# A change to a kernel

A Trainium2 kernel in raw Bass. Each change is traced through the code before it is run; then its result is given, and at the end why.

## The inputs

From the reference program:

~~~python
D_MODEL = 2048
BATCH = 1
SEQ = 512
DEPTH = 1
CHUNK = 64
Q_BLOCK = 128
ROPE_THETA = 10000.0
EPS = 1e-6
MIX_WIDTH = D_MODEL
HEAD_DIM = 128
A_WIDTH = MIX_WIDTH // 2
B_WIDTH = MIX_WIDTH - A_WIDTH
A_HEADS = A_WIDTH // HEAD_DIM
B_HEADS = B_WIDTH // HEAD_DIM
IDX_HEADS = 16
IDX_DIM = 64
TOPK_MAX = 256
SPLITS = (A_WIDTH, A_WIDTH, A_WIDTH, A_WIDTH, IDX_HEADS * IDX_DIM, IDX_DIM, IDX_HEADS,
          B_WIDTH, B_WIDTH, B_WIDTH, B_WIDTH)
N_IN = sum(SPLITS)
DEPTH_2 = 2
SB_HEADS = 8
SB_HEAD_DIM = 128
SB_WIDTH = SB_HEADS * SB_HEAD_DIM
POOL_WINDOWS = (2, 4, 8, 16)
POOL_GROUPS = len(POOL_WINDOWS)
POOL_WIDTH = D_MODEL - SB_WIDTH
POOL_GROUP_DIM = POOL_WIDTH // POOL_GROUPS
MIX_WIDTH_2 = SB_WIDTH + POOL_WIDTH
EVEN_IN = 4 * SB_WIDTH + 2 * POOL_WIDTH
BLOCK_Q = 128
RWKV_HEAD_DIM = 64
RWKV_HEADS = D_MODEL // RWKV_HEAD_DIM
DECAY_LORA = 96
ICLR_LORA = 96
GN_EPS = 64e-5
L2_EPS = 1e-12
LN_EPS = 1e-5
DEEPNORM_ALPHA = (2 * DEPTH_2) ** 0.25
def setup_inputs(seed=0):
    out = dict(first_inputs(seed))
    for name, value in second_inputs(seed + 1).items():
        if name != "x":
            out[name + "_2"] = value
    return out
def setup_inputs(seed=0):
    import zlib
    import numpy as np
    out = dict(_drawn_inputs(seed))
    spreads = {}
    factors = {'ada_b': 4.129,
     'norm_g': 8.0,
     'q_norm_g': 8.0,
     'k_norm_g': 8.0,
     'idx_k_norm_g': 8.0,
     'hgrn_lb_logits': 8.0,
     'hgrn_norm_g': 8.0,
     'ev_pool_scale_2': 4.14,
     'od_w1_2': 8.0,
     'od_w2_2': 8.0,
     'od_a0_2': 8.0,
     'od_k_k_2': 36.091,
     'od_k_a_2': 6.318,
     'od_gn_w_2': 6.85,
     'od_gn_b_2': 25.707}
    for name, (base, spread) in spreads.items():
        noise = np.random.default_rng([zlib.crc32(name.encode()), seed]).standard_normal(out[name].shape)
        drawn = base * np.exp(spread * noise) if base else spread * noise
        out[name] = jnp.asarray(drawn.astype(out[name].dtype))
    for name, factor in factors.items():
        out[name] = (out[name] * factor).astype(out[name].dtype)
    return out
~~~

## The kernel

This version passes the check below. Parts that the changes do not touch are left out, as marked.

~~~python
import math
from contextlib import ExitStack
import numpy as np
import concourse.bass as bass
from concourse import mybir
F32 = mybir.dt.float32
F32R = mybir.dt.float32r
I32 = mybir.dt.int32
ACT = mybir.ActivationFunctionType
ALU = mybir.AluOpType
AX = mybir.AxisListType
P = 128
SEQ = 512
D = 2048
KT = D // P
# ... lines 16 to 18 left out
SLOTS = 4
SKT = KT // SLOTS
GC = 512
HEADS = 8
HD = 128
IDX_HEADS, IDX_DIM, N_SEL = 16, 64, 128
# ... lines 25 to 31 left out
ALPHA = 4.0 ** 0.25
ATT_SCALE = HD ** -0.5
IDX_SCALE = IDX_DIM ** -0.5
# ... lines 35 to 40 left out
G_ATT = G_QI + 2
G_HG = G_ATT + HEADS
G_OUT1 = G_HG + HEADS
G_EVA = G_OUT1 + 4
G_POOL = G_EVA + HEADS
G_OUT2 = G_POOL + 4
G_LORA = G_OUT2 + 4
G_RW = G_LORA + 1
G_OUT3 = G_RW + 16
# ... lines 50 to 72 left out
CAUSAL = sum(ROW_W)
def wait(eng, sem, value):
    if not isinstance(value, int) or value > 0:
        eng.wait_ge(sem, value)
def tile(buf, i):
    return buf[:, bass.ds(i * SEQ, SEQ)]
def build(nc, xT, positions, cols_d, mats_d, causal_i_d, rows_d, band_d, wpool_d, lora_d, lora1_d, kw_d, ada_d, gate_d, w_d, out):
    ctx = ExitStack()
    with ctx:
        def sb(name, shape, dt=F32):
            return ctx.enter_context(nc.sbuf_tensor(name, shape, dt))
        def sem(name):
            return ctx.enter_context(nc.semaphore(name))
# ... lines 86 to 90 left out
        WS = sb("WS", [P, (2 * KT + 4 * SKT) * SEQ])
# ... lines 92 to 94 left out
        XH = placed("XH", [P, KT * SEQ], 0)
        XL = placed("XL", [P, KT * SEQ], KT * SEQ)
        WH = [placed(f"WH{r}", [P, SKT, GC], (2 * KT + SKT * r) * SEQ) for r in range(2)]
        WL = [placed(f"WL{r}", [P, SKT, GC], (2 * KT + SKT * (2 + r)) * SEQ) for r in range(2)]
        X = sb("X", [P, KT * SEQ])
        RAW = [sb(f"RAW{r}", [P, SKT * GC]) for r in range(2)]
        NWK = 18
        WK = sb("WK", [P, NWK * SEQ])
        TBL = sb("TBL", [P, CAUSAL + 4 * SEQ])
        COL = sb("COL", [P, NCOLS])
        MOD = sb("MOD", [P, 48])
# ... lines 106 to 110 left out
        SC = sb("SC", [P, 8])
        OMU = sb("OMU", [P, 6 * KT])
        GATE = [sb(f"GATE{r}", [P, SEQ]) for r in range(2)]
        PJ = ctx.enter_context(nc.psum_tensor("PJ", [P, 4, SEQ], F32))
        AB = ctx.enter_context(nc.psum_tensor("AB", [P, 4, SEQ], F32))
        def mat(name):
            i = MATS.index(name)
            return MAT[:, i * P:(i + 1) * P]
        def col(name, i=0):
            return COL[:, bass.ds(COLS[name] + i, 1)]
        def wk(i, n=1):
            return WK[:, i * SEQ:(i + n) * SEQ]
        MASK = TBL[:, 0:CAUSAL]
        COS = TBL[:, CAUSAL:CAUSAL + SEQ]
        SIN = TBL[:, CAUSAL + SEQ:CAUSAL + 2 * SEQ]
# ... lines 126 to 147 left out
        wl_ready = sem("wl_ready")
        slot_done = sem("slot_done")
        evac_a = sem("evac_a")
        evac_d = sem("evac_d")
        src_ready = sem("src_ready")
        xh_ready = sem("xh_ready")
        xl_ready = sem("xl_ready")
        x_back = sem("x_back")
        side_in = [sem(f"side_in{r}") for r in range(2)]
        S = {}
        def s(name):
# ... lines 159 to 165 stand in the diff
        ada_sum = lambda b: WS[:, b * SEQ:(b + 1) * SEQ]
        ada_row = lambda b: WS[0:1, (2 + b) * SEQ:(3 + b) * SEQ]
        SILU = SMALL[:, 48:64]
        ADA_PE = SKT - 1
        def ada_pe(pe, cg, b, squares=False):
# ... lines 171 to 181 left out
                    nc.tensor.matmul(AB[:, 0, :], mat("mean2048"), wk(16 + kt % 2), start=kt == 0,
                                     stop=kt == KT - 1).then_inc(x_sq_used, 1)
# ... lines 184 to 186 left out
            nc.tensor.matmul(AB[0:1, 2 + b, :], SC[:, 3:4], ada_sum(b), start=False, stop=True).then_inc(row_sum, 1)
# ... lines 188 to 193 left out
        def ada_act(act, cg, b):
            act.wait_ge(row_sum, cg + 1)
            wait(act, row_used, cg - 1)
            nc.scalar.activation(ada_row(b), AB[0:1, 2 + b, :], ACT.Copy).then_inc(row_out, 1)
        def ada_dve(dve, cg, b):
            wait(dve, row_sum, cg - 1)
            for k in range(SLOTS):
# ... lines 201 to 203 left out
                w, c = WK[:, (SKT * k + ADA_PE) * SEQ:SKT * (k + 1) * SEQ], SILU[:, SKT * k + ADA_PE:SKT * (k + 1)]
                if k == 0:
                    nc.vector.tensor_scalar(ada_sum(b), w, c, None, ALU.mult).then_inc(ada_added, 1)
                else:
                    nc.vector.scalar_tensor_tensor(ada_sum(b), w, c, ada_sum(b), ALU.mult,
# ... lines 209 to 236 stand in the diff
                steps(4)
        def act_split(act, G, k, w=GC):
            g = SLOTS * G + k
            wait(act, raw_in[k % 2], 16 * (2 * G + k // 2 + 1))
            wait(act, slot_done, g - 1)
            nc.scalar.activation(WH[k % 2][:, :, 0:w], narrow(RAW[k % 2], w), ACT.Copy).then_inc(wh_ready, 1)
        def dve_split(dve, G, k, w=GC):
            g = SLOTS * G + k
            wait(dve, wh_ready, g + 1)
            nc.vector.tensor_tensor(WL[k % 2][:, :, 0:w], narrow(RAW[k % 2], w),
                                    WH[k % 2][:, :, 0:w].bitcast(F32), ALU.subtract).then_inc(wl_ready, 1)
        s("lora_scaled")
        def dve_lora_split(dve, G, k):
# ... lines 250 to 256 left out
            nc.vector.tensor_tensor(raw[:, :, 0:2 * LORA], raw[:, :, 0:2 * LORA], raw[:, :, 2 * LORA:4 * LORA],
                                    ALU.subtract).then_inc(s("lora_scaled"), 1)
            dve_split(dve, G, k, 4 * LORA)
        def act_kw_split(act, G, k):
            act_split(act, G, k, KW_W)
        def dve_kw_split(dve, G, k):
            dve_split(dve, G, k, KW_W)
# ... lines 264 to 270 stand in the diff
                elif k and not last:
# ... lines 272 to 278 stand in the diff
                steps(4)
            if not last:
# ... lines 281 to 287 stand in the diff
                elif k and not last:
# ... lines 289 to 295 stand in the diff
                steps(4)
            if not last:
                next_split(dve, G + 1, 1)
            if pre is not None:
                pre()
        def act_refill(act, e, src, G, tiles=range(KT)):
            for kt in tiles:
                wait(act, src_ready, KT * e + kt + 1)
                if kt % SKT == 0:
                    wait(act, slot_done, SLOTS * (G - 1) + kt // SKT + 1)
                nc.scalar.activation(tile(XH, kt), src(kt), ACT.Copy).then_inc(xh_ready, 1)
        def dve_refill(dve, e, src, tiles=range(KT)):
            for kt in tiles:
                wait(dve, xh_ready, KT * e + kt + 1)
                nc.vector.tensor_tensor(tile(XL, kt), src(kt), tile(XH, kt).bitcast(F32),
                                        ALU.subtract).then_inc(xl_ready, 1)
        def evac_act_plain(n0, n1, scale0=1.0):
            def f():
                if scale0 != 1.0:
                    nc.scalar.activation(wk(0), PJ[:, 0, :], ACT.Copy, scale=scale0)
                    nc.scalar.activation(wk(1), PJ[:, 1, :], ACT.Copy).then_inc(evac_a, 1)
                else:
                    nc.scalar.activation(WK[:, n0 * SEQ:n1 * SEQ].rearrange("p (b n) -> p b n", n=SEQ),
                                         PJ[:, n0:n1, :], ACT.Copy).then_inc(evac_a, 1)
            return f
        def evac_dve_plain(n0, n1):
            def f():
                nc.vector.tensor_copy(WK[:, n0 * SEQ:n1 * SEQ].rearrange("p (b n) -> p b n", n=SEQ),
                                      PJ[:, n0:n1, :]).then_inc(evac_d, 1)
# ... lines 325 to 329 left out
        def att_pe(pe, h, k):
            if k == 0:
                wait(pe, s("at_sq"), h + 1)
                wait(pe, s("mix_done"), h)
                for j in range(2):
# ... lines 335 to 344 stand in the diff
                    m = nc.tensor.matmul(AB[:, b, 0:ROW_W[b]], wk(4)[:, b * P:(b + 1) * P], wk(5)[:, 0:ROW_W[b]],
                                         start=True, stop=True)
                m.then_inc(s("at_scores"), 1)
            elif k == 3:
# ... lines 349 to 363 left out
        def att_act(act, h, k):
            if k == 0:
                wait(act, s("at_stat"), h + 1)
                nc.scalar.activation(wk(6, 2).rearrange("p (b n) -> p b n", n=SEQ), AB[:, 0:2, :], ACT.Sqrt,
                                     bias=SC[:, 0:1]).then_inc(s("at_sd"), 1)
# ... lines 369 to 375 left out
            elif k == 3:
                wait(act, s("at_pt_t"), h + 1)
                nc.scalar.activation(wk(13), AB[:, 0, :], ACT.Copy)
                nc.scalar.activation(wk(14)[:, P:SEQ], AB[:, 1, P:SEQ], ACT.Copy).then_inc(s("at_pt_a"), 1)
        def att_act_pre(act, h, G):
            nc.scalar.drain()
            nc.scalar.activation(wk(4, 2), wk(0, 2), ACT.Square).then_inc(s("at_sq"), 1)
            wait(act, evac_d, G + 1)
            wait(act, s("mix_done"), h)
            nc.scalar.activation(wk(8), wk(3), ACT.Silu).then_inc(s("at_gs"), 1)
        def att_dve(dve, h, k):
            if k == 0:
                wait(dve, s("at_stat"), h + 1)
                nc.vector.tensor_copy(wk(9), AB[:, 2, :])
                wait(dve, s("at_sd"), h + 1)
# ... lines 391 to 403 stand in the diff
                wait(dve, s("at_scores"), h + 1)
                for b in range(TB):
                    nc.vector.tensor_tensor(WK[:, 10 * SEQ + ROW_O[b]:10 * SEQ + ROW_O[b] + ROW_W[b]],
                                            AB[:, b, 0:ROW_W[b]], MASK[:, ROW_O[b]:ROW_O[b] + ROW_W[b]], ALU.add)
# ... lines 408 to 425 left out
            else:
# ... lines 427 to 429 left out
                nc.vector.tensor_tensor(tile(X, h), AB[:, 0, :], wk(8), ALU.mult).then_inc(s("mix_done"), 1)
# ... lines 431 to 434 left out
        def gate_pool(pool, n, last=False):
            by_tile = lambda a: a.rearrange("p (j n) -> p j n", j=SKT)
# ... lines 437 to 495 left out
                nc.vector.tensor_tensor(wk(9), wk(8), wk(6), ALU.add).then_inc(ix("key"), 1)
        def qi_pe(pe, u, k):
# ... lines 498 to 505 left out
            elif k == 1:
                wait(pe, ix("roped"), u + 1)
                n = 0
                for hh in range(8):
                    lo = (hh % 2) * IDX_DIM
# ... lines 511 to 518 left out
        def qi_act(act, u, k):
            if k == 1:
                for n in range(32):
# ... lines 522 to 524 left out
                    nc.scalar.activation(wk(13 + n % 2)[:, 0:ROW_W[b]], AB[:, n % 4, 0:ROW_W[b]], ACT.Relu,
                                         scale=IDX_SCALE).then_inc(ix("relu"), 1)
# ... lines 527 to 533 left out
                nc.vector.tensor_tensor(wk(0, 4), wk(0, 4), wk(4, 4), ALU.add).then_inc(ix("roped"), 1)
# ... lines 535 to 633 left out
            nc.vector.tensor_tensor(wk(13), wk(4), wk(13), ALU.mult).then_inc(hg("scaled"), 1)
# ... lines 635 to 674 left out
        def hg_act(act, h, k):
            if k == 0:
                hg_act_decays(act, h)
            elif k == 1:
                wait(act, hg("tok"), h + 1)
                nc.scalar.activation(wk(8), AB[:, 1, :], ACT.Copy).then_inc(hg("kl"), 1)
            elif k == 3:
                wait(act, hg("o"), h + 1)
                nc.scalar.activation(wk(10), AB[:, 3, :], ACT.Copy)
                nc.scalar.activation(wk(11), AB[:, 3, :], ACT.Square).then_inc(hg("sq"), 1)
            elif k == 4:
                wait(act, hg("ms"), h + 1)
                nc.scalar.activation(wk(12), AB[:, 0, :], ACT.Sqrt, bias=SC[:, 0:1]).then_inc(hg("sd"), 1)
        def hg_dve(dve, h, k):
# ... lines 689 to 717 left out
            elif k == 4:
                wait(dve, hg("sd"), h + 1)
                nc.vector.reciprocal(wk(12), wk(12))
                dve.drain()
                nc.vector.scalar_tensor_tensor(wk(10), wk(10), col("hg"), wk(12), ALU.mult, ALU.mult)
# ... lines 723 to 730 stand in the diff
            def f():
                wait(act, s("res_added"), g)
                for j in (2, 3):
                    scale = MOD[:, bass.ds(32 + n + j, 1)] if gate else 1.0
                    m = nc.scalar.activation(wk(14 + j), bank[:, j, :], ACT.Copy, scale=scale)
                m.then_inc(evac_a, 1)
            return f
        def out_dve(dve, g, n, kind, bank, G):
            def f():
                if kind == 3:
                    wait(dve, x_back, 64)
                else:
                    wait(dve, s("res_in"), 16 * g + 16)
                for j in range(4):
                    if j == 2:
                        wait(dve, evac_a, G + 1)
                    y = bank[:, j, :] if j < 2 else wk(14 + j)
                    x = tile(X, n + j)
                    if kind == 1:
                        if j < 2:
                            m = nc.vector.scalar_tensor_tensor(x, y, MOD[:, bass.ds(32 + n + j, 1)], wk(j), ALU.mult,
                                                               ALU.add)
                        else:
                            m = nc.vector.tensor_tensor(x, y, wk(j), ALU.add)
                    else:
                        m = nc.vector.scalar_tensor_tensor(x, x if kind == 3 else wk(j), ALPHA, y, ALU.mult, ALU.add)
                    if j == 1:
                        m.then_inc(evac_d, 1)
                if kind == 1:
                    dve.drain().then_inc(s("res_added"), 1)
                else:
                    dve.drain().then_inc(s("res_added"), 1)
# ... lines 763 to 800 stand in the diff
        PK = lambda i, kb: WK[:, i * SEQ + COL_O[kb]:i * SEQ + COL_O[kb] + COL_W[kb]]
        BASE = 2 * HEADS
        def sb_act_pre(act, h, G):
            wait(act, evac_d, G + 1)
# ... lines 805 to 942 left out
        def mix_act(act, e, k, G):
            for kt in range(SKT * k, SKT * (k + 1)):
                wait(act, xl_ready, KT * e + kt - 7)
                nc.scalar.activation(wk(4 + kt % 8), tile(X, kt), ACT.Identity, bias=ZERO,
                                     scale=OMU[:, bass.ds(KT * (e - 3) + kt, 1)]).then_inc(s("mix_scaled"), 1)
# ... lines 948 to 975 left out
        def ws(i, n=1):
            buf, first = ((WS, 0) if i < 48 else (X, 48) if i < 64 else (RAW[0], 64) if i < 68 else (TBL, 66))
            return buf[:, (i - first) * SEQ:(i - first + n) * SEQ]
        rows = lambda f: slice(f * CH, (f + 1) * CH)
        bank = lambda i: PJ[:, i, :] if i < 4 else AB[:, i - 4, :]
# ... lines 981 to 1391 left out
        def dve_out(dve, t):
            dve.wait_ge(wv("hop"), 7 * t + 7)
            dve.wait_ge(wv("oa_sb"), t + 1)
            V(ws(T_O(t))[:, CH:], ws(T_O(t))[:, CH:], bank(0)[:, CH:], ALU.add).then_inc(wv("o"), 1)
# ... lines 1396 to 1441 left out
        def _(sp):
# ... lines 1443 to 1493 left out
            def w_load_last(k):
                wait(sp, wl_ready, SLOTS * G_OUT3 + k - 1)
                sp.dma_start(RAW[k % 2][:, :], w_d[G_OUT3 - G_QI - 1, k]).then_inc(raw_in[k % 2], 16)
# ... lines 1497 to 1506 left out
            for kt in range(KT):
                sp.wait_ge(s("ln_out"), KT + kt + 1)
                sp.dma_start(out[kt], tile(X, kt)).then_inc(s("out_stored"), 16)
            sp.wait_ge(s("out_stored"), 16 * KT)
        @block.gpsimd
        def _(pool):
            pool.wait_ge(ix("roped"), 2)
# ... lines 1514 to 1521 left out
            for g in range(4):
                wait(pool, s("res_added"), g)
                src = xT.rearrange("(k p) n -> p k n", p=P)
                pool.dma_start(blocks4(wk(0, 4)), src[:, 4 * g:4 * g + 4, :]).then_inc(s("res_in"), 16)
                pool.wait_ge(s("res_added"), g + 1)
                pool.dma_start(x1_d[4 * g:4 * g + 4].rearrange("k p n -> p k n"),
                               blocks4(X[:, 4 * g * SEQ:4 * (g + 1) * SEQ])).then_inc(s("res_stored"), 16)
# ... lines 1529 to 1532 left out
            pool.wait_ge(s("res_stored"), 64)
            for g in range(4):
# ... lines 1535 to 1540 stand in the diff
                               blocks4(X[:, 4 * g * SEQ:4 * (g + 1) * SEQ])).then_inc(s("res_stored"), 16)
            for n in range(16):
                m, g = n // 4, n % 4
                pool.wait_ge(evac_a, G_RW + n + 1)
                pool.wait_ge(evac_d, G_RW + n + 1)
# ... lines 1546 to 1548 left out
            pool.wait_ge(wl_ready, SLOTS * G_OUT3)
            pool.wait_ge(slot_done, SLOTS * G_OUT3)
            pool.dma_start(RSET, rows_d[:, 0:SEQ]).then_inc(s("reset_in"), 16)
            nc.gpsimd.memset(YT(0), 0.0)
            nc.gpsimd.memset(ws(T_F, 2), 0.0)
            nc.gpsimd.memset(ws(T_N5, 2), 0.0)
# ... lines 1555 to 1560 stand in the diff
            pe.wait_ge(ones_set, 1)
            for cg in range(6):
                if cg == 1:
                    pe.wait_ge(consts_in, 48)
                ada_pe(pe, cg, cg % 2, squares=1 <= cg <= 4)
            with pe.Fori(3, ADA_GROUPS // 2) as i:
# ... lines 1567 to 1575 left out
            pe_group(pe, G_HG, steps=lambda k: att_pe(pe, HEADS - 1, k))
            with pe.Fori(1, HEADS) as h:
                pe_group(pe, G_HG + h, steps=lambda k: hg_pe(pe, h - 1, k))
            def pe_out(G0, refill, steps=None):
                pe_group(pe, G0, refill=refill, bank=PJ, ago=1, steps=steps)
                pe_group(pe, G0 + 1, bank=AB, ago=1)
# ... lines 1582 to 1587 stand in the diff
            pe_out(G_OUT1, 1, last_hg_pe)
            pe_group(pe, G_EVA, refill=2)
            with pe.Fori(1, HEADS) as h:
                pe_group(pe, G_EVA + h, steps=lambda k: sb_pe(pe, h - 1, k))
            pe_group(pe, G_POOL, steps=lambda k: sb_pe(pe, HEADS - 1, k))
            with pe.Fori(1, 4) as g:
# ... lines 1594 to 1601 stand in the diff
                    pe_group(pe, G_RW + 4 * m + g, refill=5 + m if g == 0 else None, bank=(PJ, AB)[g % 2], ago=1)
            pe.wait_ge(evac_a, G_OUT3)
# ... lines 1604 to 1611 stand in the diff
            nc.scalar.activation(SILU, COL[:, COLS["c"]:COLS["c"] + KT], ACT.Silu).then_inc(silu_c, 1)
            ada_act(act, 0, 0)
            for kt in range(KT):
# ... lines 1615 to 1617 left out
                nc.scalar.activation(wk(16 + kt % 2), tile(X, kt), ACT.Square).then_inc(x_sq, 1)
# ... lines 1619 to 1625 left out
            nc.scalar.activation(wk(16), AB[:, 0, :], ACT.Sqrt, bias=SC[:, 0:1]).then_inc(x_sd, 1)
# ... lines 1627 to 1639 left out
            act_group(act, G_ATT, evac_act_plain(0, 2), steps=lambda k: qi_act(act, 1, k),
                      pre=lambda: att_act_pre(act, 0, G_ATT))
            with act.Fori(1, HEADS) as h:
                act_group(act, G_ATT + h, evac_act_plain(0, 2), steps=lambda k: att_act(act, h - 1, k),
                          pre=lambda: att_act_pre(act, h, G_ATT + h))
            act_group(act, G_HG, evac_act_plain(0, 2), steps=lambda k: att_act(act, HEADS - 1, k),
                      pre=lambda: hg_act_pre(act, 0, G_HG))
            with act.Fori(1, HEADS) as h:
                act_group(act, G_HG + h, evac_act_plain(0, 2), steps=lambda k: hg_act(act, h - 1, k),
                          pre=lambda: hg_act_pre(act, h, G_HG + h))
# ... lines 1650 to 1655 left out
            def act_out(G0, done, gate, next_split=act_split):
                with act.Fori(0, 1) as i:
                    for j, bank in enumerate((PJ, AB)):
                        act_group(act, G0 + 2 * i + j, out_act(act, done + 2 * i + j, 8 * i + 4 * j, gate, bank))
                for j, bank in enumerate((PJ, AB)):
                    act_group(act, G0 + 2 + j, out_act(act, done + 2 + j, 8 + 4 * j, gate, bank),
                              next_split=next_split if j else act_split)
# ... lines 1663 to 1666 left out
            with act.Fori(1, HEADS) as h:
                act_group(act, G_EVA + h, evac_act_plain(0, 2, ATT_SCALE), steps=lambda k: sb_act(act, h - 1, k),
                          pre=lambda: sb_act_pre(act, h, G_EVA + h))
            act_group(act, G_POOL, evac_act_plain(0, 2), steps=lambda k: sb_act(act, HEADS - 1, k),
                      pre=lambda: pool_act_pre(act, 0, G_POOL))
            with act.Fori(1, 4) as g:
                act_group(act, G_POOL + g, evac_act_plain(0, 2), steps=lambda k: pool_act(act, g - 1, k),
                          pre=lambda: pool_act_pre(act, g, G_POOL + g))
# ... lines 1675 to 1684 stand in the diff
            nc.scalar.activation(TW[0:LORA], TW[0:LORA], ACT.Tanh)
            with act.Fori(0, 3) as m:
                for g in range(4):
                    act_group(act, G_RW + 4 * m + g, rw_act(act, 4 * m + g, (PJ, AB)[g % 2]),
                              steps=(lambda k: k < SLOTS and mix_act(act, 6 + m, k, G_RW + 4 * m + 4)) if g == 3
                              else None)
            for g in range(4):
                act_group(act, G_RW + 12 + g, rw_act(act, 12 + g, (PJ, AB)[g % 2]), last=g == 3)
            for t in range(-4, PAIRS):
                wv_act(act, t)
            act.wait_ge(wv("done"), PAIRS)
# ... lines 1696 to 1706 stand in the diff
            nc.vector.memset(SC[:, 0:1], RMS_EPS)
            nc.vector.memset(SC[:, 1:2], LN_EPS)
            nc.vector.memset(SC[:, 2:3], GN_EPS)
            nc.vector.memset(SC[:, 3:4], 1.0).then_inc(ones_set, 1)
            nc.vector.memset(SC[:, 4:5], 0.5 * 20 * math.log(2))
            nc.vector.memset(SC[:, 5:6], 0.0)
# ... lines 1713 to 1767 left out
            for k in range(SLOTS):
                tiles = range(SKT * k, SKT * (k + 1))
# ... lines 1770 to 1784 left out
            dve_group(dve, G_HG, evac_dve_plain(2, 4), steps=lambda k: att_dve(dve, HEADS - 1, k),
                      pre=lambda: hg_dve_pre(dve, 0))
            with dve.Fori(1, HEADS) as h:
                dve_group(dve, G_HG + h, evac_dve_plain(2, 4), steps=lambda k: hg_dve(dve, h - 1, k),
                          pre=lambda: hg_dve_pre(dve, h))
            dve.drain().then_inc(src_ready, KT - 1)
# ... lines 1791 to 1796 left out
            def dve_out(G0, done, kind, next_split=dve_split):
                with dve.Fori(0, 1) as i:
                    for j, bank in enumerate((PJ, AB)):
                        G = G0 + 2 * i + j
                        dve_group(dve, G, out_dve(dve, done + 2 * i + j, 8 * i + 4 * j, kind, bank, G))
                for j, bank in enumerate((PJ, AB)):
                    G = G0 + 2 + j
                    dve_group(dve, G, out_dve(dve, done + 2 + j, 8 + 4 * j, kind, bank, G),
                              next_split=next_split if j else dve_split)
            dve.drain().then_inc(src_ready, 1)
            dve_refill(dve, 1, lambda kt: tile(X, kt), range(KT - SKT, KT))
            dve_out(G_OUT1, 0, 1)
            dve.drain().then_inc(src_ready, KT)
# ... lines 1810 to 1813 left out
            dve_group(dve, G_POOL, evac_dve_plain(2, 4), steps=lambda k: sb_dve(dve, HEADS - 1, k))
            with dve.Fori(1, 4) as g:
                dve_group(dve, G_POOL + g, evac_dve_plain(2, 4), steps=lambda k: pool_dve(dve, g - 1, k))
            for k in range(5):
                pool_dve(dve, 3, k)
            dve.drain().then_inc(src_ready, KT)
# ... lines 1820 to 1831 stand in the diff
                for g in range(4):
                    dve_group(dve, G_RW + 4 * m + g, rw_dve(dve, 4 * m + g, (PJ, AB)[g % 2]),
                              steps=(lambda k: k < SLOTS and mix_dve(dve, 6 + m, k)) if g == 3 else None)
            for g in range(4):
                dve_group(dve, G_RW + 12 + g, rw_dve(dve, 12 + g, (PJ, AB)[g % 2]), last=g == 3)
            nc.vector.tensor_scalar(OMKA, COL[:, COLS["k_a"]:COLS["k_a"] + KT], -1.0, 1.0, ALU.mult, ALU.add)
# ... lines 1838 to 1840 left out
                wv_dve(dve, t)
            nc.vector.memset(SUM, 0.0)
            dve.drain().then_inc(src_ready, KT)
# ... lines 1844 to 1856 stand in the diff
    k, m = i[:, None], i[None, :]
    same64 = (k // 64 == m // 64)
    f = {
        "ident": k == m, "mean128": np.full((P, P), 1 / 128), "mean64": same64 / 64, "ones64": same64 * 1.0,
        "mean2048": np.full((P, P), 1 / D),
# ... lines 1862 to 1876 left out
        for first in range(2):
# ... lines 1878 to 1911 left out
        for first, a in parts:
# ... lines 1913 to 1958 left out
~~~

## The check

Each version is built for the chip and then run in the instruction-level simulator with its race detector on. The run must end, and the outputs must be finite and agree with the reference within bounds. A version can fail by a data race, a semaphore race, a deadlock, NaN or inf, wrong values, a read of memory that it has not written, or a refusal by the build. The simulator fills memory that was never written with NaN and refuses most reads of bytes that still belong to an earlier tile. The race detector takes semaphore waits and drains, with what follows from them, as order. Queue order serves between TensorE's matmuls and transposes, except in the row-tile case below; on another engine it does not order a compute instruction's write after an earlier compute instruction's read, whatever the distance. It also counts as data races, when nothing orders them, two engines on one PSUM bank and 32-partition quadrant, reads included; two matmuls from different row tiles of one tiling mode into one bank and quadrant; and two Pool instructions in which different Q7 cores both read or both write the same 16 partitions, the cores being counted from each operand's start partition. A wait on an engine's compute instruction covers its earlier compute instructions. Most reads of SBUF or PSUM bytes last written under another tensor's name are refused, padding included.

## Change 1, to the kernel above

~~~diff
--- before.py
+++ after.py
@@ -159,7 +159,7 @@
             if name not in S:
                 S[name] = sem(name)
             return S[name]
-        for name in ("sq", "stat", "sd", "qn", "swapped", "roped", "scores", "masked", "expd", "probs", "pt_t",
+        for name in ("sq", "stat", "sd", "roped", "scores", "masked", "expd", "probs", "pt_t",
                      "pt_a", "pt_d", "pv", "gs"):
             s("at_" + name)
         block = ctx.enter_context(nc.Block())
@@ -209,28 +209,33 @@
                                                    ALU.add).then_inc(ada_added, 1)
         def narrow(buf, w):
             return buf[:, 0:SKT * w].rearrange("p (j n) -> p j n", j=SKT)
-        def pe_slot(pe, G, k, refill=None, tiles=4, bank=None, width=P):
+        def pe_slot(pe, G, k, refill=None, tiles=4, bank=None, width=P, between=None):
             bank = PJ if bank is None else bank
             g = SLOTS * G + k
+            wait(pe, wl_ready, g + 1)
+            order = [(n, j) for n in range(tiles) for j in range(SKT)]
             if refill is not None:
-                wait(pe, xl_ready, KT * refill + SKT * (k + 1))
-            wait(pe, wl_ready, g + 1)
-            for n in range(tiles):
-                for j in range(SKT):
-                    kt = SKT * k + j
-                    hi = WH[k % 2][:, j, n * width:(n + 1) * width]
-                    lo = WL[k % 2][:, j, n * width:(n + 1) * width]
-                    xh, xl = tile(XH, kt), tile(XL, kt)
-                    first, last = k == 0 and j == 0, k == SLOTS - 1 and j == SKT - 1
-                    nc.tensor.matmul(bank[0:width, n, :], hi, xh, start=first, stop=False)
-                    nc.tensor.matmul(bank[0:width, n, :], hi, xl, start=False, stop=False)
-                    m = nc.tensor.matmul(bank[0:width, n, :], lo, xh, start=False, stop=last)
+                order.sort(key=lambda nj: nj[1])
+            for n, j in order:
+                kt = SKT * k + j
+                if refill is not None and n == 0:
+                    wait(pe, xl_ready, KT * refill + kt + 1)
+                hi = WH[k % 2][:, j, n * width:(n + 1) * width]
+                lo = WL[k % 2][:, j, n * width:(n + 1) * width]
+                xh, xl = tile(XH, kt), tile(XL, kt)
+                first, last = k == 0 and j == 0, k == SLOTS - 1 and j == SKT - 1
+                nc.tensor.matmul(bank[0:width, n, :], hi, xh, start=first, stop=False)
+                nc.tensor.matmul(bank[0:width, n, :], hi, xl, start=False, stop=False)
+                m = nc.tensor.matmul(bank[0:width, n, :], lo, xh, start=False, stop=last)
+                if between is not None and j == SKT - 1 and n < tiles - 1:
+                    m.then_inc(s("ln_tile"), 1)
+                    between(n)
             m.then_inc(slot_done, 1)
-        def pe_group(pe, G, steps=None, refill=None, tiles=4, bank=None, ago=0, width=P):
+        def pe_group(pe, G, steps=None, refill=None, tiles=4, bank=None, ago=0, width=P, between=None):
             wait(pe, evac_a, G - ago)
             wait(pe, evac_d, G - ago)
             for k in range(SLOTS):
-                pe_slot(pe, G, k, refill, tiles, bank, width)
+                pe_slot(pe, G, k, refill, tiles, bank, width, between if k == SLOTS - 1 else None)
                 if steps is not None:
                     steps(k)
             if steps is not None:
@@ -264,7 +269,7 @@
         def act_lora_split(act, G, k):
             act.wait_ge(s("lora_scaled"), k + 1)
             act_split(act, G, k, 4 * LORA)
-        def act_group(act, G, evac, steps=None, pre=None, last=False, split=act_split, next_split=act_split):
+        def act_group(act, G, evac, steps=None, pre=None, last=False, split=act_split, next_split=act_split, by_tile=False):
             for k in range(SLOTS):
                 if 0 < k < SLOTS - 1:
                     split(act, G, k + 1)
@@ -272,7 +277,8 @@
                     next_split(act, G + 1, 0)
                 if k < SLOTS - 1 and steps is not None:
                     steps(k)
-            wait(act, slot_done, SLOTS * (G + 1))
+            if not by_tile:
+                wait(act, slot_done, SLOTS * (G + 1))
             evac()
             if steps is not None:
                 steps(3)
@@ -281,7 +287,7 @@
                 next_split(act, G + 1, 1)
             if pre is not None:
                 pre()
-        def dve_group(dve, G, evac, steps=None, pre=None, last=False, split=dve_split, next_split=dve_split):
+        def dve_group(dve, G, evac, steps=None, pre=None, last=False, split=dve_split, next_split=dve_split, by_tile=False):
             for k in range(SLOTS):
                 if 0 < k < SLOTS - 1:
                     split(dve, G, k + 1)
@@ -289,7 +295,8 @@
                     next_split(dve, G + 1, 0)
                 if k < SLOTS - 1 and steps is not None:
                     steps(k)
-            wait(dve, slot_done, SLOTS * (G + 1))
+            if not by_tile:
+                wait(dve, slot_done, SLOTS * (G + 1))
             evac()
             if steps is not None:
                 steps(3)
@@ -335,10 +342,7 @@
                     nc.tensor.matmul(AB[:, j, :], mat("mean128"), wk(4 + j), start=True, stop=True)
                 transpose_blocks(AB[:, 2, :], wk(2)).then_inc(s("at_stat"), 1)
             elif k == 1:
-                wait(pe, s("at_qn"), h + 1)
-                for j in range(2):
-                    m = nc.tensor.matmul(AB[:, j, :], mat("swap128"), wk(j), start=True, stop=True)
-                m.then_inc(s("at_swapped"), 1)
+                return
             elif k == 2:
                 wait(pe, s("at_roped"), h + 1)
                 for b in range(TB):
@@ -391,13 +395,16 @@
                 nc.vector.reciprocal(wk(6, 2), wk(6, 2))
                 dve.drain()
                 nc.vector.scalar_tensor_tensor(wk(0), wk(0), col("qg"), wk(6), ALU.mult, ALU.mult)
-                nc.vector.scalar_tensor_tensor(wk(1), wk(1), col("kg"), wk(7), ALU.mult,
-                                               ALU.mult).then_inc(s("at_qn"), 1)
+                nc.vector.scalar_tensor_tensor(wk(1), wk(1), col("kg"), wk(7), ALU.mult, ALU.mult)
+                dve.drain()
             elif k == 1:
-                wait(dve, s("at_swapped"), h + 1)
-                for j in range(2):
-                    nc.vector.tensor_tensor(wk(6 + j), AB[:, j, :], SIN, ALU.mult)
-                    nc.vector.tensor_tensor(wk(j), wk(j), COS, ALU.mult)
+                low, high = slice(0, P // 2), slice(P // 2, P)
+                qk = lambda i, part: wk(i, 2)[part].rearrange("p (j n) -> p j n", j=2)
+                pair = lambda t, part: t[part].unsqueeze(1).to_broadcast([part.stop - part.start, 2, SEQ])
+                nc.vector.scalar_tensor_tensor(qk(6, low), qk(0, high), -1.0, pair(SIN, high), ALU.mult, ALU.mult)
+                nc.vector.tensor_tensor(qk(6, high), qk(0, low), pair(SIN, low), ALU.mult)
+                dve.drain()
+                nc.vector.tensor_tensor(qk(0, slice(0, P)), qk(0, slice(0, P)), pair(COS, slice(0, P)), ALU.mult)
                 dve.drain()
                 nc.vector.tensor_tensor(wk(4, 2), wk(0, 2), wk(6, 2), ALU.add).then_inc(s("at_roped"), 1)
             elif k == 2:
@@ -723,8 +730,13 @@
                 dve.drain()
                 gate_dve(dve, HEADS + h)
                 nc.vector.tensor_tensor(tile(X, HEADS + h), wk(10), wk(5), ALU.mult).then_inc(s("mix_done"), 1)
-        SUM, RSTD = TBL[:, 0:SEQ], TBL[:, SEQ:2 * SEQ]
+        SUM, SHIFT = TBL[:, 0:SEQ], TBL[:, SEQ:2 * SEQ]
         SQR = [TBL[:, (2 + i) * SEQ:(3 + i) * SEQ] for i in range(2)]
+        SUMQ, OFF = TBL[:, 4 * SEQ:5 * SEQ], TBL[:, 5 * SEQ:6 * SEQ]
+        RSTD = SUM
+        EARLY = KT - 4
+        OFF_DVE = 4
+        POOL_STEPS = EARLY - 1 + KT - OFF_DVE
         for name in ("in", "added", "stored"):
             s("res_" + name)
         def out_act(act, g, n, gate, bank):
@@ -763,38 +775,132 @@
                     for j in range(4):
                         nc.vector.tensor_tensor(SUM, SUM, tile(X, n + j), ALU.add)
                         dve.drain()
+                    if n == EARLY - 4:
+                        dve.drain().then_inc(s("ln_sum"), 1)
             return f
-        for name in ("sum", "mean", "xc", "sq", "used", "sd", "scaled", "out"):
+        for name in ("sum", "mean", "shift", "tile", "xc", "sq", "added", "ms", "sd", "scaled", "out"):
             s("ln_" + name)
-        def ln_pe(pe, l):
-            wait(pe, s("ln_sum"), l + 1)
-            nc.tensor.matmul(AB[:, 0, :], mat("mean2048"), SUM, start=True, stop=True).then_inc(s("ln_mean"), 1)
+        def ln_mean_pe(pe, l, k):
+            if k == 0:
+                pe.wait_ge(s("ln_sum"), l + 1)
+                nc.tensor.matmul(PJ[:, 0, :], mat("mean2048"), SUM, start=True, stop=True).then_inc(s("ln_mean"), 1)
+        def ln_off_pe(pe, l, j):
+            pe.wait_ge(s("ln_xc"), KT * l + EARLY + j + 1)
+            m = nc.tensor.matmul(PJ[:, 1, :], mat("mean2048"), tile(X, EARLY + j), start=j == 0, stop=j == 3)
+            if j == 3:
+                m.then_inc(s("ln_mean"), 1)
+        def ln_ms_pe(pe, l, j):
+            pe.wait_ge(s("ln_sq"), KT * l + EARLY + j + 1)
+            nc.tensor.matmul(PJ[:, 2, :], mat("mean2048"), SQR[j % 2], start=False, stop=j == 3
+                             ).then_inc(s("ln_ms"), 1)
+        def ln_between_pe(pe, l, n):
+            if n == 1:
+                pe.wait_ge(s("ln_added"), POOL_STEPS * l + EARLY - 1)
+                nc.tensor.matmul(PJ[:, 2, :], mat("mean2048"), SUMQ, start=True, stop=False)
+                ln_off_pe(pe, l, 0)
+            elif n == 2:
+                ln_ms_pe(pe, l, 0)
+                ln_off_pe(pe, l, 1)
+                ln_ms_pe(pe, l, 1)
+        def ln_last_pe(pe, l):
+            ln_off_pe(pe, l, 2)
+            ln_ms_pe(pe, l, 2)
+            ln_off_pe(pe, l, 3)
+            ln_ms_pe(pe, l, 3)
+        def ln_square_act(act, l, kt):
+            act.wait_ge(s("ln_xc"), KT * l + kt + 1)
+            if kt == 0:
+                nc.scalar.activation(SUMQ, tile(X, 0), ACT.Square).then_inc(s("ln_sq"), 1)
+                return
+            if kt < EARLY + 2:
+                wait(act, s("ln_added"), POOL_STEPS * l + kt - 2)
+            else:
+                act.wait_ge(s("ln_ms"), 4 * l + kt - EARLY - 1)
+            nc.scalar.activation(SQR[kt % 2], tile(X, kt), ACT.Square).then_inc(s("ln_sq"), 1)
+        def ln_steps_act(act, l, k):
+            if k == 1:
+                act.wait_ge(s("ln_mean"), 2 * l + 1)
+                nc.scalar.activation(SHIFT, PJ[:, 0, :], ACT.Copy, scale=D / (P * EARLY)).then_inc(s("ln_shift"), 1)
+            if k in (1, 2):
+                for kt in range(EARLY // 2 * (k - 1), EARLY // 2 * k):
+                    ln_square_act(act, l, kt)
+        def ln_last_act(act, l):
+            for kt in range(EARLY, KT):
+                ln_square_act(act, l, kt)
+            act.wait_ge(s("ln_mean"), 2 * l + 2)
+            nc.scalar.activation(OFF, PJ[:, 1, :], ACT.Copy).then_inc(s("ln_shift"), 1)
+            nc.scalar.activation(SHIFT, PJ[:, 1, :], ACT.Square).then_inc(evac_a, 1)
+        def ln_act(act, l):
+            act.wait_ge(s("ln_sd"), 2 * l + 1)
+            nc.scalar.activation(RSTD, RSTD, ACT.Sqrt, bias=SC[:, 1:2]).then_inc(s("ln_sd"), 1)
             for kt in range(KT):
-                wait(pe, s("ln_sq"), KT * l + kt + 1)
-                nc.tensor.matmul(AB[:, 1, :], mat("mean2048"), SQR[kt % 2], start=kt == 0,
-                                 stop=kt == KT - 1).then_inc(s("ln_used"), 1)
-        def ln_act(act, l):
-            for kt in range(KT):
-                wait(act, s("ln_xc"), KT * l + kt + 1)
-                wait(act, s("ln_used"), KT * l + kt - 1)
-                nc.scalar.activation(SQR[kt % 2], tile(X, kt), ACT.Square).then_inc(s("ln_sq"), 1)
-            wait(act, s("ln_used"), KT * (l + 1))
-            nc.scalar.activation(RSTD, AB[:, 1, :], ACT.Sqrt, bias=SC[:, 1:2]).then_inc(s("ln_sd"), 1)
-            for kt in range(KT):
-                wait(act, s("ln_scaled"), KT * l + kt + 1)
+                if l == 0:
+                    act.wait_ge(src_ready, KT * 4 + kt + 1)
+                    nc.scalar.activation(tile(XH, kt), tile(X, kt), ACT.Identity, scale=col("ln_g", kt),
+                                         bias=col("ln_b", kt)).then_inc(xh_ready, 1)
+                else:
+                    act.wait_ge(s("ln_scaled"), kt + 1)
                 nc.scalar.activation(tile(X, kt), tile(X, kt), ACT.Identity, scale=col("ln_g", KT * l + kt),
                                      bias=col("ln_b", KT * l + kt)).then_inc(s("ln_out"), 1)
+        def ln_steps_dve(dve, l, k):
+            if k not in (1, 2):
+                return
+            if k == 1:
+                dve.wait_ge(s("ln_shift"), 2 * l + 1)
+            for kt in range(EARLY // 2 * (k - 1), EARLY // 2 * k):
+                nc.vector.tensor_tensor(tile(X, kt), tile(X, kt), SHIFT, ALU.subtract).then_inc(s("ln_xc"), 1)
+            if k == 2:
+                if l == 0:
+                    dve.wait_ge(s("res_in"), 16 * 8)
+                for j in range(4):
+                    x = tile(X, EARLY + j)
+                    nc.vector.scalar_tensor_tensor(x, x if l else wk(j), ALPHA, SHIFT, ALU.mult, ALU.subtract)
+                dve.drain()
+        def ln_last_dve(dve, l, G):
+            for j in range(4):
+                if j < 3:
+                    dve.wait_ge(s("ln_tile"), 3 * l + j + 1)
+                else:
+                    dve.wait_ge(slot_done, SLOTS * (G + 1))
+                x = tile(X, EARLY + j)
+                nc.vector.tensor_tensor(x, x, AB[:, j, :], ALU.add).then_inc(s("ln_xc"), 1)
+            dve.drain().then_inc(evac_d, 1)
         def ln_dve(dve, l):
-            dve.drain().then_inc(s("ln_sum"), 1)
-            wait(dve, s("ln_mean"), l + 1)
-            for kt in range(KT):
-                nc.vector.tensor_tensor(tile(X, kt), tile(X, kt), AB[:, 0, :],
-                                        ALU.subtract).then_inc(s("ln_xc"), 1)
-            wait(dve, s("ln_sd"), l + 1)
+            dve.wait_ge(s("ln_shift"), 2 * l + 2)
+            nc.vector.tensor_tensor(tile(X, 0), tile(X, 0), OFF, ALU.subtract).then_inc(s("res_added"), 1)
+            dve.wait_ge(s("ln_ms"), 4 * l + 4)
+            dve.wait_ge(evac_a, (G_OUT3 if l else G_OUT2) + 4)
+            nc.vector.tensor_tensor(RSTD, PJ[:, 2, :], SHIFT, ALU.subtract).then_inc(s("ln_sd"), 1)
+            for kt in range(1, OFF_DVE):
+                nc.vector.tensor_tensor(tile(X, kt), tile(X, kt), OFF, ALU.subtract)
+            dve.wait_ge(s("ln_sd"), 2 * l + 2)
             nc.vector.reciprocal(RSTD, RSTD)
             dve.drain()
             for kt in range(KT):
-                nc.vector.tensor_tensor(tile(X, kt), tile(X, kt), RSTD, ALU.mult).then_inc(s("ln_scaled"), 1)
+                if kt >= OFF_DVE:
+                    dve.wait_ge(s("ln_added"), POOL_STEPS * l + EARLY + kt - OFF_DVE)
+                m = nc.vector.tensor_tensor(tile(X, kt), tile(X, kt), RSTD, ALU.mult)
+                if l:
+                    m.then_inc(s("ln_scaled"), 1)
+                    continue
+                m.then_inc(src_ready, 1)
+                if kt > 1:
+                    ln_split_dve(dve, kt - 2)
+            if l == 0:
+                for kt in range(KT - 2, KT):
+                    ln_split_dve(dve, kt)
+        def ln_split_dve(dve, kt):
+            dve.wait_ge(s("ln_out"), kt + 1)
+            dve_refill(dve, 4, lambda kt: tile(X, kt), range(kt, kt + 1))
+        def ln_pool(pool, l):
+            for kt in range(1, EARLY):
+                pool.wait_ge(s("ln_sq"), KT * l + kt + 1)
+                if kt > 1:
+                    pool.drain()
+                nc.gpsimd.tensor_tensor(SUMQ, SUMQ, SQR[kt % 2], ALU.add).then_inc(s("ln_added"), 1)
+            pool.wait_ge(s("ln_shift"), 2 * l + 2)
+            for kt in range(OFF_DVE, KT):
+                nc.gpsimd.tensor_tensor(tile(X, kt), tile(X, kt), OFF, ALU.subtract).then_inc(s("ln_added"), 1)
         sk = lambda n: s("sb_" + n)
         for name in ("gs", "v_t", "v", "zt", "z", "abs", "log", "sp", "later", "arg", "w", "o"):
             sk(name)
@@ -1535,6 +1641,7 @@
                 wait(pool, s("res_added"), 4 + g)
                 pool.dma_start(blocks4(wk(0, 4)), x1_d[4 * g:4 * g + 4].rearrange("k p n -> p k n")
                                ).then_inc(s("res_in"), 16)
+            ln_pool(pool, 0)
             pool.wait_ge(s("ln_out"), KT)
             for g in range(4):
                 pool.dma_start(x1_d[4 * g:4 * g + 4].rearrange("k p n -> p k n"),
@@ -1555,6 +1662,7 @@
             nc.gpsimd.drain().then_inc(wv("y_zero"), 1)
             for t in range(PAIRS):
                 wv_pool(pool, t)
+            ln_pool(pool, 1)
         @block.tensor
         def _(pe):
             pe.wait_ge(silu_c, 1)
@@ -1582,6 +1690,12 @@
                 with pe.Fori(1, 2) as i:
                     pe_group(pe, G0 + 2 * i, bank=PJ, ago=1)
                     pe_group(pe, G0 + 2 * i + 1, bank=AB, ago=1)
+            def pe_out_ln(G0, refill, l):
+                for g in range(4):
+                    pe_group(pe, G0 + g, refill=refill if g == 0 else None, bank=(PJ, AB)[g % 2], ago=1,
+                             steps=(lambda k: ln_mean_pe(pe, l, k)) if g == 3 else None,
+                             between=(lambda n: ln_between_pe(pe, l, n)) if g == 3 else None)
+                ln_last_pe(pe, l)
             def last_hg_pe(k):
                 for j in ((0, 1), (2, 3, 4), (), (), ())[k]:
                     hg_pe(pe, HEADS - 1, j)
@@ -1594,8 +1708,7 @@
                 pe_group(pe, G_POOL + g, steps=lambda k: pool_pe(pe, g - 1, k))
             for k in range(5):
                 pool_pe(pe, 3, k)
-            pe_out(G_OUT2, 3)
-            ln_pe(pe, 0)
+            pe_out_ln(G_OUT2, 3, 0)
             pe_group(pe, G_LORA, refill=4, bank=AB, ago=1, width=LORA)
             with pe.Fori(0, 4) as m:
                 for g in range(4):
@@ -1604,8 +1717,7 @@
             pe.wait_ge(evac_d, G_OUT3)
             for t in range(-3, PAIRS):
                 wv_pe(pe, t)
-            pe_out(G_OUT3, 9)
-            ln_pe(pe, 1)
+            pe_out_ln(G_OUT3, 9, 1)
         @block.scalar
         def _(act):
             act.wait_ge(cols_in, 16)
@@ -1675,10 +1787,11 @@
             for k in range(5):
                 pool_act(act, 3, k)
             act_refill(act, 3, lambda kt: tile(X, kt), G_OUT2)
-            act_out(G_OUT2, 4, False, act_lora_split)
+            for g in range(3):
+                act_group(act, G_OUT2 + g, out_act(act, 4 + g, 4 * g, False, (PJ, AB)[g % 2]))
+            act_group(act, G_OUT2 + 3, lambda: ln_last_act(act, 0), steps=lambda k: ln_steps_act(act, 0, k),
+                      next_split=act_lora_split, by_tile=True)
             ln_act(act, 0)
-            act.drain()
-            act_refill(act, 4, lambda kt: tile(X, kt), G_LORA)
             act_group(act, G_LORA, lambda: lora_act(act), steps=lambda k: k < SLOTS and mix_act(act, 5, k, G_RW),
                       split=act_lora_split)
             act.wait_ge(evac_d, G_LORA + 1)
@@ -1696,11 +1809,10 @@
             for k in range(2):
                 act_split(act, G_OUT3, k)
             act_refill(act, 9, lambda kt: wk(kt), G_OUT3)
-            with act.Fori(0, 1) as i:
-                for j, b in enumerate((PJ, AB)):
-                    act_group(act, G_OUT3 + 2 * i + j, out_act(act, 8 + 2 * i + j, 8 * i + 4 * j, False, b))
-            for j, b in enumerate((PJ, AB)):
-                act_group(act, G_OUT3 + 2 + j, out_act(act, 10 + j, 8 + 4 * j, False, b), last=j == 1)
+            for g in range(3):
+                act_group(act, G_OUT3 + g, out_act(act, 8 + g, 4 * g, False, (PJ, AB)[g % 2]))
+            act_group(act, G_OUT3 + 3, lambda: ln_last_act(act, 1), steps=lambda k: ln_steps_act(act, 1, k), last=True,
+                      by_tile=True)
             ln_act(act, 1)
         @block.vector
         def _(dve):
@@ -1820,12 +1932,11 @@
             dve_refill(dve, 3, lambda kt: tile(X, kt))
             nc.vector.memset(SUM, 0.0)
             dve.drain()
-            dve_out(G_OUT2, 4, 2, dve_lora_split)
+            for g in range(3):
+                dve_group(dve, G_OUT2 + g, out_dve(dve, 4 + g, 4 * g, 2, (PJ, AB)[g % 2], G_OUT2 + g))
+            dve_group(dve, G_OUT2 + 3, lambda: ln_last_dve(dve, 0, G_OUT2 + 3),
+                      steps=lambda k: ln_steps_dve(dve, 0, k), next_split=dve_lora_split, by_tile=True)
             ln_dve(dve, 0)
-            for kt in range(KT):
-                dve.wait_ge(s("ln_out"), kt + 1)
-                nc.vector.drain().then_inc(src_ready, 1)
-                dve_refill(dve, 4, lambda kt: tile(X, kt), range(kt, kt + 1))
             dve_group(dve, G_LORA, lambda: lora_dve(dve), steps=lambda k: k < SLOTS and mix_dve(dve, 5, k),
                       split=dve_lora_split)
             with dve.Fori(0, 3) as m:
@@ -1844,13 +1955,10 @@
             for k in range(2):
                 dve_split(dve, G_OUT3, k)
             dve_refill(dve, 9, lambda kt: wk(kt))
-            with dve.Fori(0, 1) as i:
-                for j, b in enumerate((PJ, AB)):
-                    G = G_OUT3 + 2 * i + j
-                    dve_group(dve, G, out_dve(dve, 8 + 2 * i + j, 8 * i + 4 * j, 3, b, G))
-            for j, b in enumerate((PJ, AB)):
-                G = G_OUT3 + 2 + j
-                dve_group(dve, G, out_dve(dve, 10 + j, 8 + 4 * j, 3, b, G), last=j == 1)
+            for g in range(3):
+                dve_group(dve, G_OUT3 + g, out_dve(dve, 8 + g, 4 * g, 3, (PJ, AB)[g % 2], G_OUT3 + g))
+            dve_group(dve, G_OUT3 + 3, lambda: ln_last_dve(dve, 1, G_OUT3 + 3),
+                      steps=lambda k: ln_steps_dve(dve, 1, k), last=True, by_tile=True)
             ln_dve(dve, 1)
 def constants():
     i = np.arange(P)
~~~

### Trace

1. The diff in order.
   - Semaphores "qn" and "swapped" leave the attention list.
   - `pe_slot`/`pe_group` take `between`. Refill slots run j-outer and wait on `xl_ready` per tile.
   - `act_group`/`dve_group` take `by_tile`, which skips the whole-group `slot_done` wait.
   - `att_pe` k=1 becomes empty. `att_dve` rotates halves through partition-shifted DVE operands in wk(0), wk(1), wk(6), wk(7).
   - TBL gains SHIFT, SUMQ and OFF, and RSTD now names SUM's bytes.
   - `out_dve` increments `ln_sum` at n == 8.
   - The layer norm is rewritten over PJ banks 0 to 2, SQR, Pool sums, and new semaphores `ln_shift`, `ln_tile`, `ln_added`, `ln_ms`.
   - Pool runs `ln_pool` twice. PE uses `pe_out_ln`.
   - ACT's drain and `act_refill(act, 4, ...)` are dropped, with that split done inside `ln_act`. DVE's drain-and-refill loop is dropped too. The last output groups are unrolled.

2. Rope. Does anything overtake once the swap matmul and its two waits go? k=0 ends with a `dve.drain()` after the writes of wk(0), wk(1). The two half products then read wk(0,2) and write wk(6,2), whose earlier readers that drain covers. A second drain precedes the in-place COS multiply, and a third precedes the add. In each op both SBUF inputs start at the same partition (64, 64, then 0, 0, then 0, 0), so the quadrant hazard of the Trainium skill's VectorE page does not arise. PE reaches the scores only after `at_roped`, so AB banks 0 and 1 are free of the ACT Sqrt by way of `at_sd`. The signs depend on the SIN and swap128 tables, whose lines are left out.

3. `pe_slot` order. The stable sort gives (0,0),(1,0),(2,0),(3,0),(0,1)... The wait `KT * refill + kt + 1` falls at n=0, before any use of that tile. `start` falls on k=0, j=0 for each bank and `stop` on k=3, j=3. The last matmul is n=3, j=3, which carries `slot_done`. Every bank still gets one complete group.

4. TBL space. Block widths of 128, 256, 384, 512 would make CAUSAL 1280, giving 3328 columns; OFF ends at 3072. The defining line for ROW_W is left out. `ws` uses TBL from slot 2 upward, which the old SQR shared, so the name stays TBL.

5. Norm counts. EARLY=12, OFF_DVE=4, POOL_STEPS=11+12=23. Pool does 11 adds and 12 subtractions per norm: 23. `ln_xc` is 6+6+4=16, `ln_sq` 16, `ln_ms` 4, `ln_mean` 2, `ln_shift` 2, `ln_tile` 3. SQR reuse: kt=3 waits for 1 add, kt=13 for 11 adds, kt=14 for `ln_ms` 1, kt=15 for 2. Each covers the reader of kt-2. `res_added` comes to 8 after `ln_dve`, the value `out_act(act, 8, ...)` needs. `evac_a` and `evac_d` each rise once in the fourth group.

6. Can the fourth group deadlock? PE after tile 1 waits for 11 Pool adds and `ln_xc` 13. DVE gives the latter after `ln_tile` 1, which was already incremented. After tile 2 PE waits for `ln_sq` 13, `ln_xc` 14 and `ln_sq` 14, and none of these needs tile 3. ACT reaches its late squares after `act_lora_split(G+1, 0)`, which needs `lora_scaled` 1 from DVE and slot 2 done; both come without slot 3. DVE's j=3 waits on `slot_done`, which PE gives before `ln_last_pe`. No cycle appears.

7. PSUM. The group writes AB while `ln_*` uses PJ. Group 2's PJ is evacuated before `ln_sum`. DVE reads AB bank j while PE writes later banks. ACT reads PJ 1 only after `ln_mean` 2. The lora group reuses AB with `ago=1`, but its first matmul waits on `xl_ready`, which follows all DVE reads of AB.

8. Algebra. SHIFT is the mean of the first 1536 rows: 2048/1536 times the 1/2048 sum. Those rows then sum to zero, so OFF from the last four tiles alone is the remaining mean, and ms - OFF² is the variance. SHIFT is overwritten with OFF² only after `ln_xc` 16, past every DVE read of it. RSTD over SUM is written after `ln_ms` 4, after PE read SUM. `ln_sd` is raised by DVE and then by ACT, which waits for the first increment.

9. The dropped `act_refill`. Its `slot_done` waits on XH are replaced: `act_lora_split(G+1, 1)` waits for slot_done ≥ 4·G_LORA, so XH is free. The value fits: XH takes the affine result of X, X takes the same, and XL = X - XH.

10. Is ACT's in-place write ordered after its own read? For l=0, kt=0, the sequence is `act.wait_ge(src_ready, KT * 4 + kt + 1)`, then `nc.scalar.activation(tile(XH, kt), tile(X, kt), ...)`, then at once `nc.scalar.activation(tile(X, kt), tile(X, kt), ...)`. The first reads 512 columns of X on all partitions and the second writes the same bytes. The else branch with `ln_scaled` does not run for l=0. ACT never waits on its own `xh_ready`, and no drain stands between. The next trip's `src_ready` wait comes after the write. The skill's PSUM page calls ScalarE's queue strict FIFO, but under the stated check, queue order on an engine other than TensorE does not order a write after an earlier read. The pair stays unordered for kt=0, kt=7 and kt=15 alike. The second instruction's own read and write are one instruction and do not matter.

11. Did the old code have this pair? There X was rewritten, ACT drained, and only then did `act_refill` read X: a read after a drained write. The WAR pair is new and holds on every schedule.

12. Remaining places. Pool drains between its SUMQ adds and waits `ln_shift` 2 before touching X, after ACT's squares and PE's reads. DVE's drain after the reciprocal covers X tiles 0 to 3, and tiles 4 to 15 wait on `ln_added` 12 to 23. For l=1, X is read and written by one ACT instruction per tile, which raises no pair.

13. Weighing. Counts, banks and algebra hold; the rope relies on unseen tables but its ordering is closed. The one open access is the back-to-back ACT read and overwrite of tile(X, kt) in the first norm. The forecast is a data race reported there.

Verdict before the run: it fails with a data race (chance of passing: 9 in 100).

### Result

The version passed the check.

## Why change 1 passed

A near version deadlocked:

~~~text
DeadlockException: Deadlock detected!
simulate(): machine quiescent with 52 timeline(s) still parked — deadlock:
  core 0 I-13897: parked on SemWait { wait: SyncWait { sync_type: semaphore, id: 122, ant_name: Some("slot_done"), wait_mode: sem_ge_imm, wait_value: Some(156), wait_reg: None }, receive_overhead_ns: 4 }
  core 0 I-16938: parked on SemWait { wait: SyncWait { sync_type: semaphore, id: 122, ant_name: Some("slot_done"), wait_mode: sem_ge_imm, wait_value: Some(156), wait_reg: None }, receive_overhead_ns: 11 }
[cut]
~~~

From that version to this one:

~~~diff
--- before.py
+++ after.py
@@ -270,5 +270,5 @@
             act.wait_ge(s("lora_scaled"), k + 1)
             act_split(act, G, k, 4 * LORA)
-        def act_group(act, G, evac, steps=None, pre=None, last=False, split=act_split, next_split=act_split):
+        def act_group(act, G, evac, steps=None, pre=None, last=False, split=act_split, next_split=act_split, by_tile=False):
             for k in range(SLOTS):
                 if 0 < k < SLOTS - 1:
@@ -278,5 +278,6 @@
                 if k < SLOTS - 1 and steps is not None:
                     steps(k)
-            wait(act, slot_done, SLOTS * (G + 1))
+            if not by_tile:
+                wait(act, slot_done, SLOTS * (G + 1))
             evac()
             if steps is not None:
@@ -287,5 +288,5 @@
             if pre is not None:
                 pre()
-        def dve_group(dve, G, evac, steps=None, pre=None, last=False, split=dve_split, next_split=dve_split):
+        def dve_group(dve, G, evac, steps=None, pre=None, last=False, split=dve_split, next_split=dve_split, by_tile=False):
             for k in range(SLOTS):
                 if 0 < k < SLOTS - 1:
@@ -295,5 +296,6 @@
                 if k < SLOTS - 1 and steps is not None:
                     steps(k)
-            wait(dve, slot_done, SLOTS * (G + 1))
+            if not by_tile:
+                wait(dve, slot_done, SLOTS * (G + 1))
             evac()
             if steps is not None:
@@ -1789,5 +1791,5 @@
                 act_group(act, G_OUT2 + g, out_act(act, 4 + g, 4 * g, False, (PJ, AB)[g % 2]))
             act_group(act, G_OUT2 + 3, lambda: ln_last_act(act, 0), steps=lambda k: ln_steps_act(act, 0, k),
-                      next_split=act_lora_split)
+                      next_split=act_lora_split, by_tile=True)
             ln_act(act, 0)
             act_group(act, G_LORA, lambda: lora_act(act), steps=lambda k: k < SLOTS and mix_act(act, 5, k, G_RW),
@@ -1810,5 +1812,6 @@
             for g in range(3):
                 act_group(act, G_OUT3 + g, out_act(act, 8 + g, 4 * g, False, (PJ, AB)[g % 2]))
-            act_group(act, G_OUT3 + 3, lambda: ln_last_act(act, 1), steps=lambda k: ln_steps_act(act, 1, k), last=True)
+            act_group(act, G_OUT3 + 3, lambda: ln_last_act(act, 1), steps=lambda k: ln_steps_act(act, 1, k), last=True,
+                      by_tile=True)
             ln_act(act, 1)
         @block.vector
@@ -1933,5 +1936,5 @@
                 dve_group(dve, G_OUT2 + g, out_dve(dve, 4 + g, 4 * g, 2, (PJ, AB)[g % 2], G_OUT2 + g))
             dve_group(dve, G_OUT2 + 3, lambda: ln_last_dve(dve, 0, G_OUT2 + 3),
-                      steps=lambda k: ln_steps_dve(dve, 0, k), next_split=dve_lora_split)
+                      steps=lambda k: ln_steps_dve(dve, 0, k), next_split=dve_lora_split, by_tile=True)
             ln_dve(dve, 0)
             dve_group(dve, G_LORA, lambda: lora_dve(dve), steps=lambda k: k < SLOTS and mix_dve(dve, 5, k),
@@ -1956,5 +1959,5 @@
                 dve_group(dve, G_OUT3 + g, out_dve(dve, 8 + g, 4 * g, 3, (PJ, AB)[g % 2], G_OUT3 + g))
             dve_group(dve, G_OUT3 + 3, lambda: ln_last_dve(dve, 1, G_OUT3 + 3),
-                      steps=lambda k: ln_steps_dve(dve, 1, k), last=True)
+                      steps=lambda k: ln_steps_dve(dve, 1, k), last=True, by_tile=True)
             ln_dve(dve, 1)
 def constants():
~~~

The easiest place to break is the last output group, where PE needs its consumers before it finishes. In slot 3, `between(1)` runs `ln_off_pe(pe, l, 0)`, which waits for `ln_xc` 13 when l=0. Only `ln_last_dve` gives it. `between(2)` needs `ln_sq` 13, from `ln_last_act`. Both are the `evac()` of their groups, and `m.then_inc(slot_done, 1)` follows those waits.

`if not by_tile:` keeps this live: the evacuation starts without the whole-group wait. DVE's tiles 0 to 2 wait on `ln_tile` 1, 2, 3, and only tile 3, which PE does not need inside slot 3, waits on `slot_done`.

The near version kept `wait(..., slot_done, SLOTS * (G + 1))`. The message shows two timelines, I-13897 and I-16938, parked on `slot_done` at 156 = 4·39, so G is 38. That is `G_OUT2 + 3` if G_QI is 1 (its line is left out). The two are likely ACT and DVE. PE, likely held at `ln_xc`, could not raise slot 3's count. The deciding rule comes from the code: a wait placed before the increment that its own producer needs closes a cycle. The second norm has the same shape (not run).

The trace in hindsight. Step 10 went wrong. It took `nc.scalar.activation(tile(X, kt), tile(X, kt), ...)` directly behind the read into `tile(XH, kt)` as a certain race, under the stated rule that queue order does not order a write after an earlier read off TensorE. The run reported none. No printed wait or drain separates the pair, so the stated rule read literally and this result disagree. One likely reason, which the run does not prove, is that the writer itself reads the same tile. The skill's PSUM page calls ScalarE's queue strict FIFO, which step 10 cited and then set aside. That settles nothing further about the chip. Steps 11 and 13 inherit the error; step 11's account of the old order is right.

Step 6 found no cycle correctly: `ln_xc` 13 after `ln_tile`, `slot_done` only at j=3. It never named `if not by_tile:`, which makes that true, nor weighed this as the riskiest place.

To carry over. When a producer waits mid-group for a consumer's result, check that no wait ahead of that consumer's first step needs the whole group. Do not call an in-place ScalarE rewrite just behind a read of the same tile a certain race.
